# A change to a kernel

A Trainium2 kernel in Tile. Each change is traced through the code before it is run; then its result is given, and at the end why.

## The inputs

From the reference program:

~~~python
D_MODEL = 1024
BATCH = 1
SEQ = 512
DEPTH = 2
GRID_W = 64
CTX_LEN = 256
HEAD_DIM = 64
NA_HEADS = 8
NA_WIDTH = NA_HEADS * HEAD_DIM
WIN_R = 8
WIN_C = 16
GQA_Q_HEADS = 8
GQA_KV_HEADS = 2
GQA_GROUP = GQA_Q_HEADS // GQA_KV_HEADS
GQA_WIDTH = GQA_Q_HEADS * HEAD_DIM
GQA_KV_WIDTH = GQA_KV_HEADS * HEAD_DIM
Q_BLOCK = 128
ROPE_THETA = 10000.0
ROT_AXIS = HEAD_DIM // 2
EPS = 1e-6
SPLIT_SIZES = (NA_WIDTH, NA_WIDTH, GQA_KV_WIDTH, GQA_KV_WIDTH,
               NA_WIDTH, GQA_WIDTH, NA_WIDTH, GQA_WIDTH, D_MODEL, D_MODEL)
KV_COLS = 2 * NA_WIDTH + 2 * GQA_KV_WIDTH
IN_COLS = sum(SPLIT_SIZES)
kernel_name = "hybrid_na_gqa_prefix_dit"
_drawn_inputs = setup_inputs
def setup_inputs(seed: int = 0) -> dict:
    key = jax.random.key(seed)
    ks = jax.random.split(key, 16)
    f32 = jnp.float32
    nrm = lambda k, shape, s: jax.random.normal(k, shape, f32) * s
    return {
        "x": nrm(ks[0], (BATCH, SEQ, D_MODEL), 1.0),
        "c": nrm(ks[1], (BATCH, D_MODEL), 1.0),
        "ctx": nrm(ks[2], (BATCH, CTX_LEN, D_MODEL), 1.0),
        "c_ctx": nrm(ks[3], (D_MODEL,), 1.0),
        "w_ada": nrm(ks[4], (DEPTH, D_MODEL, 3 * D_MODEL), D_MODEL ** -0.5),
        "b_ada": nrm(ks[5], (DEPTH, 3 * D_MODEL), 0.02),
        "norm_g": 1.0 + nrm(ks[6], (DEPTH, D_MODEL), 0.05),
        "w_in": nrm(ks[7], (DEPTH, D_MODEL, IN_COLS), D_MODEL ** -0.5),
        "q_norm_a": 1.0 + nrm(ks[8], (DEPTH, HEAD_DIM), 0.05),
        "k_norm_a": 1.0 + nrm(ks[9], (DEPTH, HEAD_DIM), 0.05),
        "q_norm_b": 1.0 + nrm(ks[10], (DEPTH, HEAD_DIM), 0.05),
        "k_norm_b": 1.0 + nrm(ks[11], (DEPTH, HEAD_DIM), 0.05),
        "rpb": nrm(ks[12], (DEPTH, NA_HEADS, 2 * WIN_R - 1, 2 * WIN_C - 1), 0.1),
        "w_o_a": nrm(ks[13], (DEPTH, NA_WIDTH, D_MODEL), NA_WIDTH ** -0.5),
        "w_o_b": nrm(ks[14], (DEPTH, GQA_WIDTH, D_MODEL), GQA_WIDTH ** -0.5),
        "w_out": nrm(ks[15], (DEPTH, D_MODEL, D_MODEL), D_MODEL ** -0.5),
    }
def setup_inputs(seed=0):
    import zlib
    import numpy as np
    out = dict(_drawn_inputs(seed))
    spreads = {}
    factors = {'b_ada': 3.645,
     'norm_g': 3.98,
     'q_norm_a': 8.0,
     'k_norm_a': 8.0,
     'q_norm_b': 8.0,
     'k_norm_b': 8.0,
     'rpb': 8.0}
    for name, (base, spread) in spreads.items():
        noise = np.random.default_rng([zlib.crc32(name.encode()), seed]).standard_normal(out[name].shape)
        drawn = base * np.exp(spread * noise) if base else spread * noise
        out[name] = __import__('jax').numpy.asarray(drawn.astype(out[name].dtype))
    for name, factor in factors.items():
        out[name] = (out[name] * factor).astype(out[name].dtype)
    return out
~~~

## The kernel

This version passes the check below. Parts that the changes do not touch are left out, as marked.

~~~python
from contextlib import ExitStack
import concourse.bass as bass
import concourse.tile as tile
from concourse import mybir
from concourse._compat import with_exitstack
F32 = mybir.dt.float32
F32R = mybir.dt.float32r
BF16 = mybir.dt.bfloat16
F16 = mybir.dt.float16
AF = mybir.ActivationFunctionType
ALU = mybir.AluOpType
AX = mybir.AxisListType.X
DM = 1024
# ... lines 14 to 16 left out
HD = 64
GRID_W = 64
ROWS = 8
KT = DM // 128
# ... lines 21 to 36 left out
ON_ACT, ON_POOL, ON_SP = mybir.EngineType.Activation, mybir.EngineType.Pool, mybir.EngineType.SP
# ... lines 38 to 44 left out
C_AK, C_AV, C_BKV, C_AQ, C_BQ, C_AZ, C_BZ, C_GA, C_GB = (
# ... lines 46 to 50 left out
class Parts:
    def __init__(self, pool, own):
        self.pool, self.own = pool, own
    def tile(self, shape, dtype, tag, name, bufs):
        if tag in self.own:
            return self.own[tag]
        return self.pool.tile(shape, dtype, tag=tag, name=name, bufs=bufs)
@with_exitstack
def hybrid_kernel(es: ExitStack, tc, x, ctx, cvec, w_ada, w_ada0, small, gvec, w_in, w_o_a, w_o_b, w_out,
                  bias_int, bias_edge, rope, ident_d, out):
    nc = tc.nc
    V, S, G, T = nc.vector, nc.scalar, nc.gpsimd, nc.tensor
    cp = es.enter_context(tc.tile_pool(name="cp", bufs=1))
    bigp = es.enter_context(tc.tile_pool(name="bigp", bufs=9))
    wp = es.enter_context(tc.tile_pool(name="wp", bufs=8))
    sp = es.enter_context(tc.tile_pool(name="sp", bufs=3))
    ztp = es.enter_context(tc.tile_pool(name="ztp", bufs=2))
    drp = es.enter_context(tc.tile_pool(name="drp", bufs=1, space=bass.MemoryType.DRAM))
    uid = [0]
    def nm(s):
        uid[0] += 1
        return f"{s}_{uid[0]}"
    def big(name):
        return bigp.tile([128, 3072], F32, tag="big", name=nm(name))
    pm = {}
    def ps_pool(stack, kind, bufs, cols):
        pool = tc.tile_pool(name=nm("ps" + kind), bufs=bufs, space=bass.MemoryType.PSUM, reuse_waits="tile")
# ... lines 78 to 88 left out
        for kind, (bufs, cols) in kinds.items():
# ... lines 90 to 116 left out
    hx0 = [[big("hx") for _ in range(2)] for _ in range(2)]
    yT = [big("yT") for _ in range(2)]
    xts0, xe0 = [], []
    npool = es_n.enter_context(tc.tile_pool(name="nrm", bufs=2, reuse_waits="tile"))
    def load_x(t):
        xe = npool.tile([128, DM + 1], F32, tag="x", name=nm("x"), bufs=XB)
        G.memset(xe[:, DM:DM + 1], (DM * EPS) ** 0.5)
# ... lines 124 to 132 left out
    def ada_load(k):
        w = (npool.tile([128, 2048], F32, tag="rawx", name=nm("rawx"), bufs=RX) if k % 2 == 0
             else big("rawy")[:, 0:2048])
        nc.sync.dma_start(w, w_ada0[k])
        ada_w[k] = w
    def raw_tile():
        return wp.tile([128, 512], F32, tag="raw", name=nm("raw"), bufs=3)
    def load_raw(k):
        raw0.append(raw_tile())
        nc.sync.dma_start(raw0[k], w_in[0][128 * k:128 * k + 128, C_AK:C_AK + 512])
# ... lines 143 to 147 left out
            load_x(2 * k + 3)
    ada_load(3)
    ehalf = cp.tile([128, 32], F32, name="ehalf")
    G.memset(ehalf[:, 0:24], -0.5)
    cth = stp.tile([16, 128], F32, name="cth")
    csl = stp.tile([16, 128], F32, name="csl")
    asum = cp.tile([128, 24, 2, 2], F32, name="asum")
    scol = stp.tile([128, 8, 32], F32, name="scol")
    gcol = cp.tile([128, 68], F32, name="gcol")
    bsc = cp.tile([128, 2, 8], F32, name="bsc")
    g32 = cp.tile([128, 2, 8], F32, name="g32")
    zero = stp.tile([128, 256], F32, name="zero")
    V.memset(zero, 0.0)
    S.activation(cth, zero[0:16, 0:128], AF.Tanh)
    V.memset(scol, 0.0)
    def wake(n, cols):
        pt = psw(512, "t")
        for i in range(n):
            T.matmul(pt[:, :cols], zero[:, 0:128], zero[:, :cols], start=True, stop=True)
    def tanh():
        S.activation(cth, crow, AF.Tanh, scale=0.5)
    def silu():
        V.scalar_tensor_tensor(csl, cth, 1.0, crow, ALU.add, ALU.mult)
        V.tensor_scalar(csl, csl, 0.5, None, ALU.mult)
    def silu_b():
        pt = psw(16, "t")
        T.transpose(pt, csl, ident[0:16, 0:16])
        V.tensor_copy(scol[:, :, 0:2], pt.rearrange("p (v k) -> p k v", v=2))
    def constants():
        pt = psw(68, "t")
        T.transpose(pt, stg, ident[0:68, 0:68])
        V.tensor_copy(gcol, pt)
        V.tensor_scalar(bsc, gcol[:, 0:32].rearrange("p (l a k) -> p l a k", l=2, a=2)[:, :, 1, :], 1.0, None, ALU.add)
        V.tensor_scalar(g32, gcol[:, 32:48].rearrange("p (l k) -> p l k", l=2), 32.0, None, ALU.mult)
    modc = cp.tile([128, 2, 2, 16], F32, name="modc")
    s_w, dq = ehalf[:, 24:28], ehalf[:, 28:31]
# ... lines 184 to 199 stand in the diff
        m = modc[:, 1].rearrange("p a b -> p (a b)")
        t = pool.tile([128, 32], F32, tag="mabs", name=nm("mabs"), bufs=1)
        s_h = pool.tile([128, 4], F32, tag="s_h", name=nm("s_h"), bufs=1)
        S.activation(t, m, AF.Abs, accum_out=s_h[:, 2:3])
        shrink(s_h[:, 2:3], s_h, s_h[0:1, 3:4], 1.0)
        V.tensor_scalar(m, m, s_h[:, 0:1], None, ALU.mult)
        V.tensor_tensor(dq[:, 0:1], s_h[:, 1:2], s_w[:, 1:2], ALU.mult)
        V.tensor_tensor(dq[:, 2:3], s_h[:, 0:1], s_w[:, 0:1], ALU.mult)
        V.tensor_scalar(dq[:, 1:2], dq[:, 0:1], 0.5, None, ALU.mult)
    def mod_finish(l, sums, k0, k1):
        n = k1 - k0
        sh, sc = modc[:, l, :, k0:k1], modc[:, l, :, 8 + k0:8 + k1]
        row = lambda a: a.unsqueeze(1).to_broadcast([128, 2, n])
        V.tensor_tensor(sh, sums[:, 0].rearrange("p k v -> p v k"), row(gcol[:, 16 * l + k0:16 * l + k1]), ALU.add)
        if n == 1:
            V.scalar_tensor_tensor(sc, sums[:, 1].rearrange("p k v -> p v k"), bsc[:, l, k0:k1],
                                   row(g32[:, l, k0:k1]), ALU.add, ALU.mult)
        else:
            V.tensor_tensor(sc, sums[:, 1].rearrange("p k v -> p v k"), row(bsc[:, l, k0:k1]), ALU.add)
            V.tensor_tensor(sc, sc, row(g32[:, l, k0:k1]), ALU.mult)
    ada_row = []
    def ada_part(q):
        k0, k1 = PARTS[q]
        m = k1 - k0
        pt = psw(256 * m, "t")
        ws = [(ada_w[k].rearrange("p (i n) -> p i n", n=256 * m), i) for k in range(k0, k1) for i in range(8 // m)]
        for i, (w, c) in enumerate(ws):
            j = i % 4
            T.matmul(pt[32 * j:32 * j + 32], scol[:, i, :], w[:, c, :], start=i < 4, stop=i > 3)
        def rest():
            row = npool.tile([128, 512], F32, tag="row", name=nm("row"), bufs=1)
            S.copy(row[:, :256 * m], pt)
            ada_row.append(row)
        return rest
    def ada_turn(q):
# ... lines 235 to 240 left out
        def rest():
            sums = npool.tile([128, 2, 2, 2], F32, tag="sums", name=nm("sums"))
            V.tensor_reduce(sums.rearrange("p a f v -> p (a f) v") if m == 2 else sums[:, :, 0],
                            pt.rearrange("p (f j v) -> p f v j", f=2 * m, j=4)[:, :, 0:2, :], AX, ALU.add)
            mod_finish(0, sums[:, :, 0:m], k0, k1)
        return rest
    def ada_steps(l, tiles, halves, nv, pool, queue=None):
        cb = {}
        def load(h):
            cb[h] = pool.tile([128, 2, 512], F32, tag="cb", name=nm("cb"), bufs=1)
            for v in range(nv):
                src = cd[8 * v + 4 * h:8 * v + 4 * h + 4].rearrange("k p -> (k p)").unsqueeze(0)
                nc.sync.dma_start(cb[h][:, v, :], src.to_broadcast([128, 512]))
# ... lines 254 to 256 left out
        def dot(h, i, v):
# ... lines 258 to 261 left out
            behind(ON_DVE, lambda: V.tensor_tensor_reduce(o, w, cb[h][:, v, :], 1.0, 0.0, ALU.mult, ALU.add,
                                                          asum[:, i, h, v:v + 1]))
        res = []
        for h in halves:
            res += [lambda h=h: load(h)] + [lambda h=h, i=i, v=v: dot(h, i, v) for i in tiles for v in range(nv)]
# ... lines 267 to 284 left out
    def make_hx(l, t, xt, hx, pool):
        full = pool.tile([128, 8, 128], F32, tag="full", name=nm("full"), bufs=1)
        ss = sp.tile([128, 1], F32, tag="ss1", name=nm("ss1"))
        S.activation(full.rearrange("p a b -> p (a b)"), xt, AF.Square, accum_out=ss)
        G.tensor_scalar(ss, ss, DM * EPS, None, ALU.add)
        G.tensor_tensor(ss, ss, ehalf[:, 0:1], ALU.pow)
        y = pool.tile([128, DM], F32, tag="y", name=nm("y"), bufs=2)
        V.tensor_scalar(y, xt, ss, None, ALU.mult)
        hp["late"] += [lambda h=h: turn_hx(l, t, y, h, hx, pool) for h in range(2)]
# ... lines 294 to 301 left out
            S.activation(full[:, k, :], pt[:, 128 * k:128 * k + 128], AF.Identity,
                         bias=modc[:, l, v, kk:kk + 1], scale=modc[:, l, v, 8 + kk:9 + kk])
        hi, lo = [a[:, 4 * h:4 * h + 4, 128 * t:128 * t + 128] for a in hx]
        V.tensor_copy(hi, full)
        V.tensor_tensor(lo, full, hi, ALU.subtract)
    def start_ss(t):
        junk = npool.tile([128, DM + 1], F32, tag="junk", name=nm("junk"), bufs=1)
        ss = npool.tile([128, 1], F32, tag="ss0", name=nm("ss0"), bufs=XB)
        S.activation(junk, xe0[t], AF.Square, accum_out=ss)
        def scale(h):
            V.tensor_scalar(xts0[t][:, 512 * h:512 * h + 512], xts0[t][:, 512 * h:512 * h + 512], ss, None, ALU.mult)
        def rest():
            G.tensor_tensor(ss, ss, ehalf[:, 0:1], ALU.pow)
            scale(0)
            return lambda: scale(1)
        return rest
    def start_turn(t, h):
        pt = psw(512, "t")
        for k in range(4):
            T.transpose(pt[:, 128 * k:128 * k + 128], xts0[t][:, 512 * h + 128 * k:512 * h + 128 * k + 128], ident)
        return lambda copy: copy(yT[h].rearrange("p (k n) -> p k n", k=4)[:, :, 128 * t:128 * t + 128],
                                 pt.rearrange("p (k n) -> p k n", k=4))
    def start_mod(k, n0, n1, eng=None):
        d = yT[k // 4].rearrange("p (k n) -> p k n", k=4)[:, k % 4, :]
        hi, lo = hx_k(hx0, 0, k), hx_k(hx0, 1, k)
        for v, (c0, c1) in enumerate(((n0, min(n1, 512)), (max(n0, 512), n1))):
            if c0 < c1:
                V.tensor_scalar(d[:, c0:c1], d[:, c0:c1], modc[:, 0, v, 8 + k:9 + k], modc[:, 0, v, k:k + 1],
                                ALU.mult, ALU.add)
        S.copy(R(hi[:, n0:n1]), d[:, n0:n1])
        return lambda e: e.tensor_tensor(R(lo[:, n0:n1]), d[:, n0:n1], hi[:, n0:n1], ALU.subtract)
    def split_hi(raw):
        hi = wp.tile([128, 512], F32R, tag="whi", name=nm("whi"), bufs=8)
        S.copy(hi, raw)
        return hi
    def split_lo(raw, hi, eng):
# ... lines 338 to 347 stand in the diff
        else:
            G.tensor_scalar(raw, raw, s_w[:, 0:1], None, ALU.mult)
            G.tensor_tensor(lo, raw, hi, ALU.subtract)
        return hi, lo
    def load_w(src, col0, n, nk, lo_eng, k0=0, own=None, bufs=8, scaled=False):
# ... lines 353 to 359 stand in the diff
                continue
            hi = pool.tile([128, 512], F32R, tag="whi" + x, name=nm("whi"), bufs=bufs)
            S.copy(hi[:, :n], raw[:, :n])
            lo = pool.tile([128, 512], F32R, tag="wlo" + x, name=nm("wlo"), bufs=bufs)
            e = lo_eng(k)
            e.tensor_tensor(lo[:, :n], raw[:, :n], F(hi[:, :n]), ALU.subtract)
            res.append((hi, lo))
        return res
# ... lines 368 to 374 stand in the diff
                hi, lo = split_scaled(raw, wp, "", 8, lo_eng(i))
                res += [(hi[:, c:c + 256], lo[:, c:c + 256]) for c in (0, 256)]
                continue
            hi = wp.tile([128, 512], F32R, tag="whi", name=nm("whi"), bufs=8)
            S.copy(hi, raw)
            lo = wp.tile([128, 512], F32R, tag="wlo", name=nm("wlo"), bufs=8)
            lo_eng(i).tensor_tensor(lo, raw, F(hi), ALU.subtract)
# ... lines 382 to 387 stand in the diff
        return hx[part][k // 4].rearrange("p (k n) -> p k n", k=4)[:, k % 4, :]
    def mm3(ps, lhs, rhs, first, last):
        T.matmul(ps, lhs[0], rhs[0], start=first, stop=False)
        T.matmul(ps, lhs[0], rhs[1], start=False, stop=False)
        T.matmul(ps, lhs[1], rhs[0], start=False, stop=last)
    def tok_mm(ps, w, n, a, t, k0, k1):
        for k in range(k0, k1):
            hi, lo = a(0, k), a(1, k)
            mm3(ps, (hi[:, 128 * t:128 * t + 128], lo[:, 128 * t:128 * t + 128]),
                (w[k][0][:, :n], w[k][1][:, :n]), k == 0, k == KT - 1)
    def tok_proj(w, n, a, t, evac):
        ps = psw(n)
        tok_mm(ps, w, n, a, t, 0, KT)
        evac(t, ps)
        turn_late(hp["lag"])
    def chan_proj(w, f, a, n0, n1, evac, late=0):
        ps = psw(n1 - n0)
        nk = len(w)
        wh = lambda k, i: w[k][i][:, 128 * f:128 * f + 128]
        act = lambda k, i: a(i, k)[:, n0:n1]
        for k in range(late):
            T.matmul(ps, wh(k, 0), act(k, 0), start=k == 0, stop=False)
            T.matmul(ps, wh(k, 1), act(k, 0), start=False, stop=False)
        for k in range(late):
            T.matmul(ps, wh(k, 0), act(k, 1), start=False, stop=False)
        for k in range(late, nk):
            mm3(ps, (wh(k, 0), wh(k, 1)), (act(k, 0), act(k, 1)), k == 0, k == nk - 1)
        evac(f, n0, n1, ps)
    hp = {"late": [], "lag": 0}
    def latest(engine, n):
        return [i.name for i in nc.cur_bb.bb.instructions if i.engine == engine][-n:]
    def behind(engine, fn, after=None):
        n = len(nc.cur_bb.bb.instructions)
        after = latest(engine, 1) if after is None else after
        fn()
        for i in nc.cur_bb.bb.instructions[n:]:
            if i.engine == engine:
                for last in after:
                    tc.add_manual_dep(i, last, mybir.DependencyInfo(
                        mybir.DependencyClass.NoSync, mybir.DependencyReason.DATA), reason="program order")
                after = [i.name]
    def turn_late(n):
        while len(hp["late"]) > n:
            behind(ON_PE, hp["late"].pop(0))
    def run(fill, n):
        for _ in range(min(n, len(fill))):
            fill.pop(0)()
    def open_heads(stack, name, bufs):
        hp["p"] = stack.enter_context(tc.tile_pool(name=name, bufs=bufs, reuse_waits="tile"))
        hp["sq"] = [hp["p"].tile([128, 8, HD + 1], F32, name=nm("sq"), bufs=1) for _ in range(2)]
        for sq in hp["sq"]:
            V.memset(sq[:, :, HD:HD + 1], HD * EPS)
    def set_eps():
        for sq in hp["sq"]:
            V.tensor_scalar(sq[:, :, HD:HD + 1], dq[:, 2:3].unsqueeze(1).to_broadcast([128, 8, 1]), dq[:, 2:3],
                            HD * EPS, ALU.mult, ALU.mult)
    def head_ss(ps, nh, ss):
        sq = hp["sq"][0]
        hp["sq"].reverse()
        S.activation(sq[:, :nh, 0:HD], ps.rearrange("p (h d) -> p h d", d=HD), AF.Square)
        V.tensor_reduce(ss, sq[:, :nh], AX, ALU.add)
    def head_pow(ss, n):
        G.tensor_tensor(ss, ss, ehalf[:, :n], ALU.pow)
# ... lines 451 to 459 left out
    def to_channels(*a):
        hp["late"].append(lambda: turn(*a))
# ... lines 462 to 481 left out
    def evac_na(dst, perm, g, bufs=2, copy=None):
        def f(t, ps):
            y = hp["p"].tile([128, 512], F32, tag="y", name=nm("y"), bufs=bufs)
# ... lines 485 to 491 left out
    def size(v, junk, mx):
        S.activation(junk, v, AF.Abs)
# ... lines 494 to 505 left out
    def rope_heads(npair, ps, rs, ta, tb, dst, t):
        nh, n = 2 * npair, 128 * npair
        y = hp["p"].tile([128, 512], F32, tag="ry", name=nm("ry"), bufs=2)
        mul_heads(y[:, :n], ps, rs, nh)
        r = hp["p"].tile([128, n], F32, tag=f"rr{npair}", name=nm("rr"), bufs=4 if npair == 1 else 3)
# ... lines 511 to 513 left out
        if tb is not None:
            G.tensor_tensor(yv, yv, tb.unsqueeze(1).to_broadcast([128, nh, 64]), ALU.mult)
# ... lines 516 to 519 left out
    def layer(l, hx, nxt, start):
        first = l == 0
# ... lines 522 to 525 left out
        W = w_in[l]
# ... lines 527 to 537 left out
        def fill_chunks(col0, dst, spill, silu, eng):
            def evac(f, n0, n1, ps):
# ... lines 540 to 546 left out
                if spill is not None:
                    (nc.sync if not first else G if silu else S).dma_start(spill[:, f, n0:n1], d)
            res = []
            for i in range(2):
                st = {}
                def ld(i=i, st=st):
                    st["w"] = load_w2(W, col0 + 256 * i, KT, eng, not first)
# ... lines 554 to 557 left out
        def tied(fn):
            behind(ON_DVE, fn, latest(ON_DVE, 4))
# ... lines 560 to 569 left out
        def g_chunks(c):
            col0 = (C_GA, C_GB, C_GA + 512, C_GB + 512)[c]
            return fill_chunks(col0, None, gs[c], False, mix_lo)
        gated = {}
        def hilo_tiles(name):
            return [big(name + part).rearrange("p (f n) -> p f n", f=4) for part in "hl"]
        def hilo(src, dst, fs, lo_eng=G, parts=((0, ntok),)):
# ... lines 577 to 583 left out
        def o_chunks(br, prepare, evac):
# ... lines 585 to 587 left out
            for i in range(4):
                st = {}
                def ld(i=i, st=st):
                    st["w"] = load_w2(src, 256 * i, 4, pool_lo if br == "b" and i == 0 else mix_lo)
# ... lines 592 to 596 left out
            return res
        def prepare():
            gated["a"] = hilo_tiles("ga")
            hilo(za, gated["a"], range(4))
            for c in (0, 2):
                tg[c] = big("tg")
                load_tg(c)
        def tg_part(c, f, n0, n1):
            return tg[2 * (f // 4) + c].rearrange("p (f n) -> p f n", f=4)[:, f % 4, n0:n1]
        def evac_a(f, n0, n1, ps):
            a = tg_part(0, f, n0, n1)
            V.scalar_tensor_tensor(a, a, 1.0, ps, ALU.add, ALU.mult)
        bgp_es = ExitStack()
        kav = big("ka").rearrange("p (j n) -> p j n", j=4)
        if first:
            w, pss = start()
            scale_gk()
            es_n.close()
            st_es.close()
            open_heads(bgp_es, f"cp{l}", 1)
            ys = []
            def evac_ak(ts):
                n = 8 * len(ts)
                ss = sp.tile([128, 32], F32, tag="ss32", name=nm("ss32"), bufs=1)
                for i, t in enumerate(ts):
                    y = hp["p"].tile([128, 512], F32, tag="y", name=nm("y"), bufs=YB)
                    (V.tensor_copy if t % 2 else S.copy)(y, pss[t])
                    head_ss(y, 8, ss[:, 8 * i:8 * i + 8])
                    ys.append(y)
                head_pow(ss[:, :n], n)
                for i, t in enumerate(ts):
                    mul_heads(ys[t], ys[t], ss[:, 8 * i:8 * i + 8], 8)
                    to_channels(ys[t], 4, kav, t, False, gk)
            evac_ak(AKG[0])
            hp["lag"] = 4
# ... lines 632 to 638 stand in the diff
                tok_proj(w, 512, a_hx, t, evac_na(kav, False, gk, 4))
            bg = gate_steps((0, 1), hp["p"])
            run(bg, 1)
        per_bg = -(-len(bg) // (3 + qt))
        vf = big("vf").rearrange("p (t n) -> p t n", t=6)
        vab = big("va")
        va = vab.bitcast(F16).rearrange("p (t h q d) -> p t h q d", t=6, h=8, q=2)
        vsa = sp.tile([128, 4], F32, tag="vsa", name=nm("vsa"), bufs=1)
        vmx = sp.tile([128, 8], F32, tag="vmx", name=nm("vmx"), bufs=1)
        def evac_va(t, ps):
            S.copy(vf[:, t, :], ps)
            size(ps, vab[:, 512 * t:512 * t + 512], vmx[:, t:t + 1])
        def split_va():
            V.tensor_reduce(vmx[:, 6:7], vmx[:, 0:6], AX, ALU.max)
            shrink(vmx[:, 6:7], vsa, vsa[0:1, 2:3], 0.5 / P_UP)
            if not first:
                V.tensor_scalar(vsa[:, 1:2], vsa[:, 1:2], dq[:, 0:1], dq[:, 0:1], ALU.mult, ALU.mult)
# ... lines 656 to 662 stand in the diff
                if t == 0:
                    for ts in AKG[1:]:
                        evac_ak(ts)
                hp["lag"] = max(2, hp["lag"] - (t > 0))
# ... lines 667 to 673 stand in the diff
        for c in range(4):
            gates += g_chunks(c)
        fill = in_order(fill + gates[:n_na])
        run(fill, 2)
        for t in range(qt):
            tok_proj(w, 512, a_hx, t, evac_na(qav, True, gq, YB if first else 4))
            if t == 0:
                split_va()
            run(bg, per_bg)
        run(bg, len(bg))
        for i in range(PRE_NA * len(spans)):
            run(fill, 1)
            turn_late(1 if i == 0 else 0)
        turn_late(0)
        bgp_es.close()
        if True:
            def softmax_tail(p, n, r, total, pieces, on_act=False):
                V.reciprocal(r, r)
                V.tensor_scalar(r, r, P_UP, None, ALU.mult)
                for i, (c0, c1) in enumerate(pieces):
                    if on_act:
                        S.activation(p[:, c0:c1], p[:, c0:c1], AF.Copy, scale=r[:, i:i + 1])
                    else:
                        V.tensor_scalar(p[:, c0:c1], p[:, c0:c1], r[:, i:i + 1], 0.0, ALU.mult, ALU.add,
                                        accum_out=total[:, 1:2])
            def transpose_split(blocks, n0=0, n1=512):
                att["turn"] += 1
                pt = psw(512, "s" if att["spare"] and att["turn"] % 2 else "t")
                for src, c0 in blocks:
                    if c0 is None:
                        T.transpose(pt.rearrange("p (s n) -> p s n", n=64)[:, 0:8:7, :], src, ident)
                    else:
                        T.transpose(pt[:, c0:c0 + 128], src, ident)
                if att["spare"]:
                    hl = p_tile().bitcast(F16)
                else:
                    hl = att["p"].tile([128, 1024], F16, tag="pt", name=nm("pt"), bufs=att["nt"])
# ... lines 711 to 714 left out
            def head_out(po, e, dst, eng=None, back=None):
# ... lines 716 to 725 left out
                (eng or G).tensor_tensor(dst, dst, a, ALU.mult)
            def turned(p, n, out, eng):
                if att["w"] == 512 and n == 512:
                    h = att["p"].tile([128, 2, n], F16, tag="hc", name=nm("hc"), bufs=1)
                else:
                    h = att["p"].tile([128, 2, n], F16, tag="h", name=nm("h"), bufs=att["nh"])
# ... lines 732 to 754 left out
            def stage_k(src, e, kh, kl, dup):
# ... lines 756 to 758 left out
                (G if dup else V).tensor_tensor(rows(kl, e), k, F(rows(kh, e)), ALU.subtract)
# ... lines 760 to 774 left out
            def ctx_scores(q, kh, kl, ct, late=True):
# ... lines 776 to 785 left out
                for i in range(2):
                    S.activation(p[:, 256 * i:256 * i + 256], pss[:, 256 * i:256 * i + 256], AF.Exp,
                                 bias=mx[:, i:i + 1], accum_out=r[:, i:i + 1])
                if not late:
                    softmax_tail(p, 512, r, mx, [(0, 256), (256, 512)])
                turned(p, 512, ct.rearrange("p a i k n -> p (a i k) n"), G)
# ... lines 792 to 826 left out
            turns = big("ht").bitcast(F16)
            def na_scores(h, q, kh, kl):
# ... lines 829 to 831 left out
                for i in range(4):
# ... lines 833 to 836 left out
                    else:
                        o = 128 * (i - 1)
                        step = 512 - o
                        def sl(k, o=o, step=step):
                            a = k[:, o:o + 256]
                            return bass.AP(tensor=a.tensor, offset=a.offset,
                                           ap=[a.ap[0], [step, 2], [1, 256]])
# ... lines 844 to 850 left out
                    S.activation(p[:, :512], p[:, :512], AF.Exp, bias=mx[:, 0:1], scale=-1.0,
                                 accum_out=r[:, 0:1])
                    softmax_tail(p, 512, r[:, 0:1], mx, [(0, 512)], i in NA_ACT)
                    at = [(0, 64, 0), (448, 512, 64)] if i == 0 else [(128 * i - 64, 128 * i + 64, 0)]
                    turned(p[:, 256:512], 256, [(ht[:, :, a:b], n, n + b - a) for a, b, n in at], G)
                    ps_.append(p)
                    run(att["bg"], 1)
                return ps_, ht
            def na_values(h, ps_):
# ... lines 860 to 878 left out
                head_out(po, e, zv[64 * e:64 * e + 64, h // 2, 0:512], V if h == 7 else G, vsa[:, 1:2])
                return vsl
            def pipeline(fill, spread, scores_of, values_of, last=None, bg=[]):
                n = len(fill)
                prev = None
                for h in range(8):
# ... lines 885 to 888 left out
                    run(fill, len(fill) - (n - n * min(h + 1, spread) // spread))
                    prev = st
                if last is not None:
                    run(fill, len(fill))
                    last()
                run(bg, len(bg))
                att["spare"] = True
                values_of(7, prev)
                run(fill, len(fill))
# ... lines 898 to 919 left out
            tails = latest(ON_ACT, 6)
            na_es.close()
            open_ps(x=5)
            bp_es = ExitStack()
            open_heads(bp_es, f"bp{l}", 2)
            tabs = hp["p"].tile([128, 2, 2, 4, 64], F32, name=nm("tabs"), bufs=1)
            cosn = hp["p"].tile([128, 512], F32, tag="cosn", name=nm("cosn"), bufs=1)
            cosn = cosn.rearrange("p (a t n) -> p a t n", a=2, t=4)
            nc.sync.dma_start(cosn, rope)
            gbc = hp["p"].tile([128, 2, 64], F32, name=nm("gbc"), bufs=1)
            nc.sync.dma_start(gbc, gvec[:, 128 * l:128 * l + 128].to_broadcast([128, 128]))
            V.tensor_scalar(gbc[:, 1, :], gbc[:, 1, :], 8.0, None, ALU.mult)
            def make_tabs(i):
                for j in range(2):
                    V.tensor_tensor(tabs[:, i, j], cosn[:, j],
                                    gbc[:, i, :].unsqueeze(1).to_broadcast([128, 4, 64]), ALU.mult)
            make_tabs(1)
            vf = hp["p"].tile([128, 6, 128], F32, name=nm("vf"), bufs=1)
            vbig = big("vb")
            vb = vbig[:, 0:768].bitcast(F16).rearrange("p (t h q d) -> p t h q d", t=6, h=2, q=2)
            vs = vbig[:, 2944:2946]
            kbv = hp["p"].tile([128, 1, 768], F32, name=nm("kb"), bufs=1)
            gk = R(big("gk")).rearrange("p (a n) -> p a n", a=4)
            gkt = [(gk[:, 2 * e], gk[:, 2 * e + 1]) for e in range(2)]
            def evac_bkv(t, ps):
                rs = head_rstd(ps[:, 0:128], 2)
                if t < 4:
                    rope_heads(1, ps[:, 0:128], rs, tabs[:, 1, 0, t], tabs[:, 1, 1, t], kbv, t)
                else:
                    rope_heads(1, ps[:, 0:128], rs, gbc[:, 1, :], None, kbv, t)
                S.copy(vf[:, t, :], ps[:, 128:256])
            def split_vb():
                size(vf.rearrange("p t n -> p (t n)"), vbig[:, 1152:1920], vbig[:, 2946:2947])
                shrink(vbig[:, 2946:2947], vs, vbig[0:1, 2948:2949], 0.5)
                if not first:
                    V.tensor_scalar(vs[:, 1:2], vs[:, 1:2], dq[:, 0:1], dq[:, 0:1], ALU.mult, ALU.mult)
# ... lines 956 to 969 stand in the diff
                behind(ON_ACT, load_q, tails)
            hp["lag"] = 3
            for t in range(6):
                tok_proj(w, 256, a_hx, t, evac_bkv)
                if t == 2:
                    behind(ON_DVE, lambda: make_tabs(0))
                run(bg, 1)
                run(wb, 2)
            hp["lag"] = 2
            qbv = big("qb").rearrange("p (j n) -> p j n", j=4)
            fill = in_order(gates[n_na:] + o_chunks("a", prepare, evac_a), first)
            run(fill, 2)
            def evac_bq(t, ps):
                rs = head_rstd(ps, 8)
                if t < 4:
                    rope_heads(4, ps, rs, tabs[:, 0, 0, t], tabs[:, 0, 1, t], qbv, t)
                else:
                    rope_heads(4, ps, rs, gbc[:, 0, :], None, qbv, t)
# ... lines 988 to 994 stand in the diff
                    e = STAGE_T.index(t)
                    stage_k(kbv[:, 0, :], e, gkt[e][0], gkt[e][1], True)
            zb = big("zb")
            for i in range(PRE_GQ * len(spans)):
                run(fill, 1)
                turn_late(1 if i == 0 else 0)
            bp_es.close()
            gq_es = open_att(f"gq{l}", 768, NP_GQ[l], 0, NH_GQ[l])
            open_ps(s=(2, 1024), v=(1, 512))
            if first:
                pm["v_for"] = (2,)
            nc.sync.dma_start(zb.rearrange("p (f n) -> p f n", f=4)[:, :, :ntok], zs[:, :, :ntok])
            V.memset(vbig[:, 2950:2951], -P_LOG)
            lift = vbig[:, 2950:2951].to_broadcast([128, 768])
            def gq_scores(q, kh, kl):
                ht = att["p"].tile([128, 4, 12, 128], F16, tag="ht", name=nm("ht"), bufs=2)
                r = att["p"].tile([128, 4], F32, tag="r4", name=nm("r4"), bufs=3)
                for i in range(4):
                    pss = ps_score(768)
                    scores(pss, q[:, 128 * i:128 * i + 128], kh, kl,
                           [(0, 512, cut(0, 512)), (512, 256, cut(512, 768))])
                    p = p_tile()
                    mx = sp.tile([128, 2], F32, tag="mx", name=nm("mx"), bufs=8)
                    V.tensor_tensor_reduce(p, pss, lift, -1.0, 3e38, ALU.add, ALU.min, mx[:, 0:1])
                    S.activation(p, pss, AF.Exp, bias=mx[:, 0:1], accum_out=r[:, i:i + 1])
                    turned(p, 768, ht[:, i], G if i in SPLIT_POOL else V)
                    run(att["bg"], 1)
                return ht, r
            def gq_values(h, st):
                ht, r = st
                e, kv = h % 2, h // 4
                def vsl(t):
                    return vb[:, t, kv].rearrange("p q d -> p (q d)")
                dst = zb.rearrange("p (f n) -> p f n", f=4)[64 * e:64 * e + 64, h // 2, 0:512]
                divide(psw(512, "t"), r, e, dst, vs[:, 1:2])
# ... lines 1030 to 1034 left out
                head_out(po, e, dst, V if h == 7 else G)
                return vsl
            def gq_first(h):
                kh, kl = gkt[h // 4]
                q = stage_q(qbv[:, h // 2, :], h % 2)
                ht = gq_scores(q, kh, kl)
                if not first:
                    return ht, None
                if h % 2 == 0:
                    ct = vbig[:, 2432:2944].bitcast(F16).rearrange("p (a i k n) -> p a i k n", a=2, i=2, k=2)
                else:
                    ct = att["p"].tile([128, 2, 2, 2, 128], F16, tag="ct", name=nm("ct"), bufs=1)
                return ht, ctx_scores(q, kh, kl, ct)
            def early():
                for c in (1, 3):
                    tg[c] = big("tg")
                    load_tg(c)
                gated["b"] = hilo_tiles("gb")
                hilo(zb, gated["b"], range(3))
            own = {"cb": vbig[:, 1152:2176].rearrange("p (v n) -> p v n", v=2),
                   "junk": vbig[:, 2176:2432].bitcast(BF16)}
            bg = gate_steps((1,), Parts(att["p"], own)) if first else []
            pipeline(fill, 8, gq_first, values_of(zb, gq_values, vs[:, 1:2], True), early, bg)
            gq_es.close()
        with tc.tile_pool(name=f"mrg{l}", bufs=1, reuse_waits="tile") as mp:
            open_ps(x=5)
            extra = lambda name: mp.tile([128, 3072], F32, tag="extra", name=nm(name))
            gv = mp.tile([128, nv, DM], F32, tag="gate", name=nm("gate"), bufs=1)
            for v in range(nv):
                src = gd[l][8 * v:8 * v + 8].rearrange("k p -> (k p)").unsqueeze(0)
                nc.sync.dma_start(gv[:, v, :], src.to_broadcast([128, DM]))
            hilo(zb, gated["b"], [3], V, spans)
            mg = []
            def evac_b(f, n0, n1, ps):
                a, b = tg_part(0, f, n0, n1), tg_part(1, f, n0, n1)
                V.scalar_tensor_tensor(b, b, 1.0, ps, ALU.add, ALU.mult)
                V.tensor_tensor(a, a, b, ALU.add)
                hi, lo = [m[:, f % 4, n0:n1] for m in mg[f // 4]]
                S.copy(R(hi), a)
# ... lines 1074 to 1080 stand in the diff
                if i % 2 == 0:
# ... lines 1082 to 1088 stand in the diff
            for t in range(nt):
                xt = xv[t // 3][:, t % 3, :]
                nc.sync.dma_start(xt, x_src(t) if first else xs1[128 * t:128 * t + 128, :])
                xts.append(xt)
            a_m = lambda part, k: R(mg[k // 4][part][:, k % 4, :])
            bg = ada_steps(1, range(16), (1,), 2, mp, G) + [lambda: ada_mod(1), lambda: scale_mod(mp)] if first else []
            run(bg, 1)
            per_bg = -(-len(bg) // nt)
            for n in range(2):
                w = load_w(w_out[l], 512 * n, 512, KT, mix_lo)
                def evac_o(t, ps, n=n):
                    cs = slice(512 * n, 512 * n + 512)
                    t1 = mp.tile([128, 512], F32, tag="t1", name=nm("t1"), bufs=2)
                    V.tensor_tensor(t1, ps, gv[:, 0 if t < 4 else 1, cs], ALU.mult)
                    xt = xts[t]
                    V.tensor_tensor(xt[:, cs], xt[:, cs], t1, ALU.add)
                    if not first:
                        nc.sync.dma_start(o_lat[16 * t:16 * t + 16][:, :, cs], xt[:, cs])
                    elif n == 1:
                        if t < 4:
                            G.dma_start(xs1[128 * t:128 * t + 128, :], xt)
                        late.append(lambda: make_hx(1, t, xt, nxt(), mp))
                late = []
                if first and n == 1:
                    hp["lag"] = 2
                for t in range(nt):
                    if not first and n == 1 and t == nt - 1:
# ... lines 1116 to 1121 stand in the diff
                for c0, c1 in ((0, 256), (256, 512)):
                    ws = [(hi[:, c0:c1], lo[:, c0:c1]) for hi, lo in w]
                    cs = slice(512 + c0, 512 + c1)
                    ps = psw(c1 - c0)
                    tok_mm(ps, ws, c1 - c0, a_m, nt - 1, 0, KT)
                    t1 = mp.tile([128, 512], F32, tag="t1", name=nm("t1"), bufs=2)[:, :c1 - c0]
                    V.tensor_tensor(t1, ps, gv[:, 0, cs], ALU.mult)
                    xt = xts[nt - 1]
                    V.tensor_tensor(xt[:, cs], xt[:, cs], t1, ALU.add)
                    (nc.sync if c0 else S).dma_start(o_lat[16 * nt - 16:16 * nt][:, :, cs], xt[:, cs])
    def in_turn(fn):
        for e in (ON_PE, ON_DVE, ON_ACT, ON_POOL, ON_SP):
            fn = lambda e=e, fn=fn: behind(e, fn)
        fn()
    def start():
        w, pss, later = [], [], list(range(3, 6))
        def prod(k, t, part=None):
            if len(pss) <= t:
                pss.append(psw())
            hi, lo = [R(hx_k(hx0, i, k)[:, 128 * t:128 * t + 128]) for i in range(2)]
            if part != 1:
                T.matmul(pss[t], hi, w[k][0], start=k == 0, stop=False)
                T.matmul(pss[t], hi, w[k][1], start=False, stop=False)
            if part != 0:
                T.matmul(pss[t], lo, w[k][0], start=False, stop=k == KT - 1)
        def body():
            half1, los = [], []
            def split_w(k, hi):
                w.append(split_lo(raw0[k], hi, V))
                if k + 3 < KT:
                    load_raw(k + 3)
            wake(6, 256)
            norm0 = start_ss(0)
            tanh()
            half1.append(norm0())
# ... lines 1157 to 1251 left out
            for k in range(2, KT):
# ... lines 1253 to 1255 left out
                for t in range(6):
# ... lines 1257 to 1262 left out
                    if k + 1 < KT:
# ... lines 1264 to 1285 left out
    def nxt():
        if not hx1:
            hx1.extend([big("hx").bitcast(F16).rearrange("p (k n) -> p k n", k=8) for _ in range(2)])
# ... lines 1289 to 1291 left out
_INS = ['x', 'ctx', 'cvec', 'w_ada', 'w_ada0', 'small', 'gvec', 'w_in', 'w_o_a', 'w_o_b', 'w_out',
# ... lines 1293 to 1355 left out
~~~

## The check

Each version is built for the chip and then run in the instruction-level simulator with its race detector on. The run must end, and the outputs must be finite and agree with the reference within bounds. A version can fail by a data race, a semaphore race, a deadlock, NaN or inf, wrong values, a read of memory that it has not written, or a refusal by the build. The simulator fills memory that was never written with NaN and refuses most reads of bytes that still belong to an earlier tile. Tile gives a tile its slot at its first write; tiles of one tag take their slots in the order in which the code first writes them, while other ready work may be reordered; a deadlock over slots is found when the kernel is built. The race detector takes semaphore waits and drains, with what follows from them, as order. Queue order serves between TensorE's matmuls and transposes, except in the row-tile case below; on another engine it does not order a compute instruction's write after an earlier compute instruction's read, whatever the distance. It also counts as data races, when nothing orders them, two engines on one PSUM bank and 32-partition quadrant, reads included; two matmuls from different row tiles of one tiling mode into one bank and quadrant; and two Pool instructions in which different Q7 cores both read or both write the same 16 partitions, the cores being counted from each operand's start partition. A wait on an engine's compute instruction covers its earlier compute instructions. Most reads of SBUF or PSUM bytes last written under another tensor's name are refused, padding included.

## Change 1, to the kernel above

~~~diff
--- before.py
+++ after.py
@@ -184,16 +184,25 @@
     def bound_steps(a, b, pool, space):
         n = b - a
         sums = pool.tile([128, n + 1], F32, tag="wsum", name=nm("wsum"), bufs=1)
+        def piece(i):
+            return space[:, 768 * (i % 4):768 * (i % 4) + 672]
+        def load(i):
+            k, c = i // 8, 672 * (i % 8)
+            G.dma_start(piece(i), w_in[1][128 * k:128 * k + 128, c:c + 672])
         def step(i):
-            k, c = i // 8, 672 * (i % 8)
-            t = space[:, 768 * (i % 4):768 * (i % 4) + 672]
-            S.dma_start(t, w_in[1][128 * k:128 * k + 128, c:c + 672])
-            S.activation(t, t, AF.Abs, accum_out=sums[:, i - a:i - a + 1])
+            if i == a:
+                for j in range(a, min(a + 4, b)):
+                    load(j)
+                return
+            m = i - 1
+            behind(ON_ACT, lambda: S.activation(piece(m), piece(m), AF.Abs, accum_out=sums[:, m - a:m - a + 1]))
+            if m + 4 < b:
+                load(m + 4)
         def done():
             if a:
                 V.tensor_copy(sums[:, n:n + 1], s_w[:, 2:3])
             V.tensor_reduce(s_w[:, 2:3], sums[:, 0:n + (a > 0)], AX, ALU.max)
-        return [lambda i=i: step(i) for i in range(a, b)] + [done]
+        return [lambda i=i: step(i) for i in range(a, b + 1)] + [done]
     def bound_done():
         shrink(s_w[:, 2:3], s_w, s_w[0:1, 3:4], 1.0)
     def scale_mod(pool):
@@ -338,10 +347,12 @@
         lo = wp.tile([128, 512], F32R, tag="wlo", name=nm("wlo"), bufs=8)
         eng.tensor_tensor(lo, raw, F(hi), ALU.subtract)
         return hi, lo
+    def raw_l1():
+        return wp.tile([128, 512], F32, tag="wlo", name=nm("raw"), bufs=8)
     def split_scaled(raw, pool, x, bufs, eng):
         n = raw.shape[-1]
-        hi = pool.tile([128, 512], F32, tag="whi" + x, name=nm("whi"), bufs=bufs).bitcast(F16)[:, :n]
-        lo = pool.tile([128, 512], F32, tag="wlo" + x, name=nm("wlo"), bufs=bufs).bitcast(F16)[:, :n]
+        pair = pool.tile([128, 512], F32, tag="whi" + x, name=nm("whi"), bufs=bufs).bitcast(F16)
+        hi, lo = pair[:, 0:n], pair[:, 512:512 + n]
         S.activation(hi, raw, AF.Copy, scale=s_w[:, 0:1])
         if eng is V:
             V.scalar_tensor_tensor(lo, raw, s_w[:, 0:1], hi, ALU.mult, ALU.subtract)
@@ -353,7 +364,7 @@
         pool, x = (wp, "") if own is None else (own, "x")
         res = []
         for k in range(k0, k0 + nk):
-            raw = raw_tile()
+            raw = raw_l1() if scaled else raw_tile()
             nc.sync.dma_start(raw[:, :n], src[128 * k:128 * k + 128, col0:col0 + n])
             if scaled:
                 res.append(split_scaled(raw[:, :n], pool, x, bufs, lo_eng(k)))
@@ -368,7 +379,7 @@
     def load_w2(src, col0, nk, lo_eng, scaled=False):
         res = []
         for i in range(nk // 2):
-            raw = raw_tile()
+            raw = raw_l1() if scaled else raw_tile()
             nc.sync.dma_start(raw.rearrange("p (k n) -> p k n", k=2),
                               src[256 * i:256 * i + 256, col0:col0 + 256].rearrange("(k p) n -> p k n", k=2))
             if scaled:
@@ -382,6 +393,7 @@
             res += [(hi[:, c:c + 256], lo[:, c:c + 256]) for c in (0, 256)]
         return res
     pool_lo = lambda k: G
+    vec_lo = lambda k: V
     bq_lo = lambda k: G if k % 4 == 0 else V
     mix_lo = lambda k: V if k % 2 == 1 else G
     def hx_k(hx, part, k):
@@ -632,7 +644,7 @@
             bg = ada_steps(1, range(16), (0,), 2, hp["p"])
         else:
             open_heads(bgp_es, f"cp{l}", 1)
-            w = load_w(W, C_AK, 512, KT, mix_lo, scaled=True)
+            w = load_w(W, C_AK, 512, KT, vec_lo, scaled=True)
             set_eps()
             hp["lag"] = 2
             for t in range(6):
@@ -656,7 +668,7 @@
             for t in range(0, 6, 2):
                 halves(vf[:, t:t + 2, :].rearrange("p t (h d) -> p (t h) d", d=64),
                        va[:, t:t + 2].rearrange("p t h q d -> p (t h) q d"), vsa[:, 0:1])
-        w = load_w(W, C_AV, 512, KT, mix_lo, scaled=not first)
+        w = load_w(W, C_AV, 512, KT, mix_lo if first else vec_lo, scaled=not first)
         for t in range(6):
             tok_proj(w, 512, a_hx, t, evac_va)
             if first:
@@ -667,7 +679,7 @@
             if t > 2:
                 run(bg, per_bg)
         qav = big("qa").rearrange("p (j n) -> p j n", j=4)
-        w = load_w(W, C_AQ, 512, KT, mix_lo, own=hp["p"], scaled=not first)
+        w = load_w(W, C_AQ, 512, KT, mix_lo if first else vec_lo, own=hp["p"], scaled=not first)
         za = big("za")
         fill = fill_chunks(C_AZ, lambda: za, None, True, mix_lo) + fill_chunks(C_BZ, None, zs, True, mix_lo)
         gates = []
@@ -956,14 +968,15 @@
                 halves(vf.rearrange("p t (h d) -> p (t h) d", h=2), vb.rearrange("p t h q d -> p (t h) q d"),
                        vs[:, 0:1])
             bg = gate_steps((0,), hp["p"]) if first else []
-            wb = bound_steps(0, 36, hp["p"], big("wb")) if first else []
-            w = load_w2(W, C_BKV, KT, mix_lo, not first)
+            wb = bound_steps(0, 28, hp["p"], big("wb")) if first else []
+            w = load_w2(W, C_BKV, KT, mix_lo if first else vec_lo, not first)
             if not first:
                 set_eps()
             w_q = []
             def load_q():
-                w_q.extend(load_w(W, C_BQ, 512, 4, bq_lo, scaled=not first)
-                           + load_w(W, C_BQ, 512, 4, bq_lo, 4, hp["p"], 4, not first))
+                lo = bq_lo if first else vec_lo
+                w_q.extend(load_w(W, C_BQ, 512, 4, lo, scaled=not first)
+                           + load_w(W, C_BQ, 512, 4, lo, 4, hp["p"], 4, not first))
             if first:
                 load_q()
             else:
@@ -988,7 +1001,7 @@
             for t in range(qt):
                 tok_proj(w_q, 512, a_hx, t, evac_bq)
                 run(bg, 2)
-                run(wb, 4 if t < 5 else len(wb))
+                run(wb, 3 if t < 5 else len(wb))
                 if t == STAGE_T[0]:
                     split_vb()
                 if t in STAGE_T:
@@ -1074,7 +1087,7 @@
                 V.tensor_tensor(R(lo), a, hi, ALU.subtract)
             chunks = o_chunks("b", None, evac_b)
             chunks[0][0]()
-            wb = bound_steps(36, 64, mp, extra("wb")) + [bound_done] if first else []
+            wb = bound_steps(28, 64, mp, extra("wb")) + [bound_done] if first else []
             for i in range(4):
                 if i < 3:
                     chunks[i + 1][0]()
@@ -1082,7 +1095,7 @@
                     mg.append(hilo_tiles("m"))
                 for piece in chunks[i][1]:
                     piece()
-                    run(wb, 2)
+                    run(wb, 1)
             nt = 6 if first else 4
             xv = [a.rearrange("p (t n) -> p t n", t=3) for a in (big("xt0"), extra("xt1"))]
             xts = []
@@ -1116,6 +1129,8 @@
                         break
                     tok_proj(w, 512, a_m, t, evac_o)
                     run(bg, per_bg)
+                    if first:
+                        run(wb, 4)
                     run(late, len(late))
                 turn_late(0)
             if not first:
~~~

### Trace

1. Hunks in order.
 - `bound_steps`: DMAs move from `S` to `G`, four pieces of `space` are loaded ahead, each Abs goes through `behind(ON_ACT, ...)`, and there are b-a+1 steps plus `done`.
 - `raw_l1`: scaled raw tiles take tag "wlo" of `wp`.
 - `split_scaled`: hi and lo are halves of one "whi" tile.
 - `load_w`, `load_w2`: choose `raw_l1` when scaled.
 - `vec_lo`, and its use for C_AK, C_AV, C_AQ, C_BKV, C_BQ in layer 1.
 - First `wb`: 0..28 instead of 0..36, and 3 steps per trip instead of 4 in the query loop.
 - Merge `wb`: 28..64 in `extra("wb")`, one step per piece instead of two, and `run(wb, 4)` added inside the output projection loop.

2. Steps of `bound_steps(0, 28)`. i=0 loads pieces 0..3. i=1 does Abs on piece 0 and loads 4 into slot 0. i=14 does Abs on 13 and loads 17 into slot 1. i=28 does Abs on 27 and loads nothing. The reload after an in-place Abs is a tracked write-after-read on the tile. Columns 672*7+672 = 5376 = IN_COLS, so the source stays in bounds. The list has 29 + 1 = 30 entries. The runs are 6*2 = 12, then 5*3 = 15, then the rest at t=5; layer 0 keeps six query tiles, as `if t < 5` expects. `done` is reached, and `sums[:, 0:28]` are all written. This place holds.

3. `split_scaled`: the pair has 512 fp32 = 1024 fp16 columns; hi takes 0:512 and lo takes 512:1024 at n=512. They are disjoint, and both are written before matmuls read them. On V, `scalar_tensor_tensor(lo, raw, s_w, hi, mult, subtract)` has SBUF operands starting at partition 0, so no quadrant mismatch arises. On G the old two-op form remains.

4. Can "wlo" run out in layer 1? A raw tile lives from its DMA to its last read by the lo operation, and no scaled lo takes a "wlo" slot any more. Eight slots serve as a ring whose release depends only on S and V (or G) splits. The "whi" ring keeps 8 slots with the same lifetimes as before. The raws of the `own` case come from `wp` while the pair comes from "whix". No cycle shows in the printed lines.

5. Merge `wb`: `bound_steps(28, 64, mp, extra("wb"))` gives 37 steps, `done`, then `bound_done`: 39 entries, indices 0..38. The number of pieces per chunk is in left-out lines; a 256-column chunk has two f blocks, and 768 tokens need at least two spans under the 512-column bank limit, so four pieces per chunk with two spans. The old list had 28 + 1 + 1 = 30 entries and 16*2 = 32 turns, which agrees. So 16 entries now run in the chunk loop, indices 0..15. The remaining 23 run in the projection loop, four per t: n=0, t=0 runs 16..19, t=3 runs 28..31, t=4 runs 32..35, t=5 runs 36..38.

6. Which slot does the merge `wb` hold? `mp` has `bufs=1`, and `extra` is `mp.tile([128, 3072], F32, tag="extra", ...)` with no `bufs`. One slot exists. The next tile of that tag is `extra("xt1")` in `xv`, first written at `nc.sync.dma_start(xt, x_src(t) ...)` for t=3. That write stands before the projection loop. Earlier, all 30 entries had been issued by then, so `wb` could be released before `xt1` needed the slot. Now accesses of `wb` come after it: index 36 (step i=64, Abs on piece 63) is its last one, at n=0, t=5.

7. Is that only a delay, or a cycle? `xt1` waits for the release of `wb`, which depends on all accessors, so on the Abs of piece 63. What does that Abs wait for? `behind(ON_ACT, ...)` ties it to the last ACT instruction emitted. In trip t=5 `run(bg, per_bg)` comes before `run(wb, 4)`. `bg` holds 1 load, 16*2 = 32 dots, `ada_mod(1)`, `scale_mod(mp)`: 35, one run first, so `per_bg` = ceil(34/6) = 6. Trips 0..4 run 30, trip 5 runs the last two dots, `ada_mod` and `scale_mod`. The left-out tail of `ada_steps` could shift these counts, yet `scale_mod` is last and ends within n=0 in any case.

8. `scale_mod` issues `S.activation(t, m, AF.Abs, ...)` over `modc[:, 1]`, which must follow `ada_mod(1)` and the `asum` dots. Each dot is `behind(ON_DVE, ...)`, hence ordered after the DVE instruction emitted last. In trip t=3 that is `V.tensor_tensor(xt[:, cs], xt[:, cs], t1, ALU.add)` from `evac_o`, with `xt = xts[3]`, a view of `xt1`. Dots of trips 3 to 5 therefore cannot precede an instruction that reads `xt1`.

9. The cycle closes: load of `xt1` ← release of `wb` ← Abs of piece 63 ← ACT order, at or after `scale_mod`'s Abs ← `ada_mod` ← dots of t=3..5 ← add on `xts[3]` ← load of `xt1`. The body of `ada_mod` is left out, but its name, its place after the dots and `modc[:, 1]` as the only input of `scale_mod` leave no other writer. Reordering ready work cannot help, because none of the links is ready.

10. A second fault in the same place: `scale_mod` reads `s_w[:, 1:2]` and `s_w[:, 0:1]` at n=0, t=5, while `bound_done`, which writes them through `shrink`, is index 38, issued after it in that same trip. `s_w` is `ehalf[:, 24:28]`, and the memset covers only 0:24. Those columns would be read unwritten. This would show only in simulation.

11. Weighing: the `split_scaled` and `raw_l1` parts hold on the printed lines. The shared "extra" slot makes a cycle on every schedule and is met when the kernel is built; the unwritten `s_w` read would come later, at run time. The forecast is a deadlock over the slot of `extra`.

Verdict before the run: it deadlocks (chance of passing: 4 in 100).

### Result

The version deadlocked.

~~~text
DeadlockException: Deadlock detected!
Tile xt1_1241_6387 (needed by I-6391, InstDMACopy from kernel.py::1104) is waiting for a slot of tag 'extra' of pool 'mrg0' (bufs=1); all of that tag's slots are held by wb_1200_6038.
Tile rawb_1303_6682 (needed by I-6683, InstDMACopy from kernel.py::265) is waiting for a slot of tag 'rawb' of pool 'mrg0' (bufs=4); all of that tag's slots are held by rawb_1293_6626, rawb_1295_6631, rawb_1297_6636, rawb_1301_6677.
Tile t1_1308_6722 (needed by I-6723, InstTensorTensor from kernel.py::1115) is waiting for a slot of tag 't1' of pool 'mrg0' (bufs=2); all of that tag's slots are held by t1_1292_6623, t1_1300_6674.
Tile raw_1400_7178 (needed by I-7179, InstDMACopy from kernel.py::368) is waiting for a slot of tag 'wlo' of pool 'wp' (bufs=8); all of that tag's slots are held by wlo_1318_6763, wlo_1321_6769, wlo_1324_6775, wlo_1327_6781, wlo_1330_6787, wlo_1333_6793, wlo_1336_6799, wlo_1339_6805.
Tile raw_2094_10642 (needed by I-10643, InstDMACopy from kernel.py::383) is waiting for a slot of tag 'raw' of pool 'wp' (bufs=3); all of that tag's slots are held by raw_2059_10487, raw_2062_10493, raw_2091_10636.
Tile psx_1379_7060 (needed by I-7061, InstMatmult from kernel.py::402) is waiting for a slot of tag 'x' of pool 'psx_1192' (bufs=5); all of that tag's slots are held by psx_1307_6697, psx_1340_6807, psx_1347_6845, psx_1361_6941, psx_1370_7001.
If the tiles on a line above must be live at the same time, raise bufs= for their tag or give some of them another tag.
  line 1366, in kernel: with _tile.TileContext(nc, schedule_with_timeline_sim=True) as tc:
~~~

## Trying a fix

Steps 6 and 7 found this: the message's xt1_1241_6387, the DMA at line 1104, waits for the one 'extra' slot of 'mrg0', held by wb_1200_6038. Every merge bound step must precede that DMA; this also puts `bound_done` before `scale_mod`, as step 10 requires.

~~~diff
--- before.py
+++ after.py
@@ -1096,5 +1096,6 @@
                 for piece in chunks[i][1]:
                     piece()
-                    run(wb, 1)
+                    run(wb, 3)
+            run(wb, len(wb))
             nt = 6 if first else 4
             xv = [a.rearrange("p (t n) -> p t n", t=3) for a in (big("xt0"), extra("xt1"))]
@@ -1130,6 +1131,4 @@
                     tok_proj(w, 512, a_m, t, evac_o)
                     run(bg, per_bg)
-                    if first:
-                        run(wb, 4)
                     run(late, len(late))
                 turn_late(0)
~~~

The 39 entries take 13 turns of three, within the 16 likely pieces, and the final drain empties the list whatever the count. The last access of `wb` then precedes the first write of `xt1`, and `s_w` is written before `scale_mod`. The four-deep loads, Pool DMAs and tied Abs steps remain. The risk is a fault not yet reached in layer 1's shared "wlo" ring or the packed pair; no tile or space is added, so passing is likelier. Chance of passing: 83 in 100.

The patched version passed the check.

The run confirms that, with every access of `wb` issued before `xt1`'s first write, the cycle over the `extra` slot is gone, and that no other fault shows in the check; the patched version was not run on a chip. It cures the cycle but gives up the spread into the projection loop and the one step per piece, and no run tested the `run(wb, 3)` hunk alone. "Every merge bound step must precede that DMA" is too strong: `done` and `bound_done` do not touch `wb`, the Abs steps and the loads need only be free of work that waits for `xt1`, and with `wb` under another tag, room permitting, the steps need only end before `scale_mod`.

## Why change 1 failed

Tiles of one tag with `bufs=1` share a slot, and Tile releases it only after all accessors of its holder. So no access of the old tile may depend on work that needs the new tile; this is Tile's rule, while the tag and the order come from the code. Before the change, `run(wb, 2)` gave 32 turns (the piece count is inferred) for 30 entries, so the list ended before `xt1`'s first write.

On a chip. The build stops while the instructions are being ordered, so no program exists and nothing reaches a chip.

The trace in hindsight. Steps 6 to 9 decided it.

Step 4, "release depends only on S and V (or G) splits", is false: unscaled `lo` tiles still take "wlo" and are read by matmuls. Also false is "the same lifetimes as before" for the "whi" ring: a packed pair is held until the last matmul on its lo half too, and with weights as `lhs`, as in `chan_proj`, `mm3` reads lo last. The finding that no cycle shows in these rings agrees with the passing run.

Step 9, "`modc[:, 1]` as the only input of `scale_mod`", is false: it also reads `s_w[:, 0:1]` and `s_w[:, 1:2]`. The cycle does not rest on that.

Four pieces per chunk (step 5) and the bodies of `ada_mod` and `shrink` rested on left-out lines.

Step 10's early `s_w` read was never reached by a run. The patched version lacks it: `run(wb, 3)` in the chunk loop issues `bound_done` before the projection loop, and so before `scale_mod`.

To carry over. When work on a staging tile is spread later in the code, check whether another tile of the same tag that needs its slot is first written in between, and whether anything, a data dependence or an order added by `behind`, makes an access of the old tile wait for work that needs the new one.
